# A change to a kernel

A Trainium2 kernel in raw Bass. Each change is traced through the code before it is run; then its result is given, and at the end why.

## The inputs

From the reference program:

~~~python
D_MODEL = 2048
BATCH = 1
SEQ = 256
DEPTH = 1
MLA_HEADS = 8
QK_NOPE = 128
QK_ROPE = 64
V_HEAD = 128
Q_LORA = 512
KV_LORA = 512
ROPE_THETA = 10000.0
Q_BLOCK = 128
GDN_HEADS = 8
GDN_DK = 128
GDN_DV = 128
CONV_WIDTH = 4
CHUNK = 64
GDN_QK = GDN_HEADS * GDN_DK
GDN_V = GDN_HEADS * GDN_DV
CONV_CH = 2 * GDN_QK + GDN_V
D_FF = ((8 * D_MODEL // 3 + 255) // 256) * 256
EPS = 1e-6
IN_SIZES = (Q_LORA, KV_LORA, QK_ROPE, GDN_QK, GDN_QK, GDN_V, GDN_V, GDN_HEADS, GDN_HEADS, 2 * D_MODEL)
IN_WIDTH = Q_LORA + KV_LORA + QK_ROPE + 2 * GDN_QK + 2 * GDN_V + 2 * GDN_HEADS + 2 * D_MODEL
GRID_W = 64
MIX_WIDTH = D_MODEL
CONV_WIDTH_2 = MIX_WIDTH // 2
NA_HEADS = 16
NA_HEAD_DIM = (MIX_WIDTH - CONV_WIDTH_2) // NA_HEADS
NA_WIDTH = NA_HEADS * NA_HEAD_DIM
CONV_KERNEL = 31
WIN_ROWS_MAX = 8
WIN_COLS = 16
D_FF_2 = 4 * D_MODEL
IN_COLS = 2 * CONV_WIDTH_2 + 3 * NA_WIDTH
RMS_EPS = 1e-6
LN_EPS = 1e-5
NEG_INF = -1e30
_drawn_inputs = setup_inputs
def setup_inputs(seed=0):
    out = dict(first_inputs(seed))
    for name, value in second_inputs(seed + 1).items():
        if name != "x":
            out[name + "_2"] = value
    return out
def setup_inputs(seed=0):
    import zlib
    import numpy as np
    out = dict(_drawn_inputs(seed))
    spreads = {}
    factors = {'b_ada': 4.874,
     'norm_mix': 8.0,
     'norm_ffn': 8.0,
     'q_a_norm': 8.0,
     'kv_a_norm': 8.0,
     'gdn_norm': 8.0,
     'b_dw_2': 4.215,
     'conv_ln_b_2': 7.949,
     'rpb_2': 8.0}
    for name, (base, spread) in spreads.items():
        noise = np.random.default_rng([zlib.crc32(name.encode()), seed]).standard_normal(out[name].shape)
        drawn = base * np.exp(spread * noise) if base else spread * noise
        out[name] = jnp.asarray(drawn.astype(out[name].dtype))
    for name, factor in factors.items():
        out[name] = (out[name] * factor).astype(out[name].dtype)
    return out
~~~

## The kernel

This version passes the check below. Parts that the changes do not touch are left out, as marked.

~~~python
import numpy as np
import concourse.bass as bass
from concourse import mybir
from contextlib import ExitStack
T = 256
NRAW, NHL = 5, 3
LAG, EVLAG, AHEAD = 3, 4, 2
N_TILES = 6864
N_ADA = 192
WOUT_ORDER = [8, 9, 10, 11, 12, 13, 14, 0, 1, 2, 3, 4, 5, 6, 7, 15]
GROUPS = 4
ERA = 17
HAND = 4
TAPS = 4
COLS = {}
_n = 0
# ... lines 17 to 23 stand in the diff
CONSTS = {}
_n = 0
for _name, _w in (("ident", 128), ("ones", 128), ("tri", 128), ("ch", 128), ("lm", 768), ("mm", 256), ("nm", 256),
# ... lines 27 to 29 left out
NCONST = _n
def const_array():
    a = np.zeros((128, NCONST), np.float32)
    def put(name, v):
        o, w = CONSTS[name]
        a[:, o:o + w] = v
# ... lines 36 to 60 left out
    def wait_ge(self, *signals):
        for s in signals:
            if s is None:
                continue
            if isinstance(s, list):
                self.wait_ge(*s)
            elif s[1] > self.passed.get(s[0], 0):
                self.e.wait_ge(self.sem[s[0]], s[1])
                self.passed[s[0]] = s[1]
class Walk:
    def __init__(self, mine):
        self.mine = mine
        self.count = {}
# ... lines 74 to 76 left out
    def do(self, step, sem, *a, n=1, **k):
        at = self.count.get(sem, 0)
        self.count[sem] = at + n
        if step in self.mine:
            self.mine[step](*a, **(dict(k, at=at) if n > 1 else k))
        return (sem, at + n)
    def load(self, step, sem, *a, **k):
        at = self.count.get(sem, 0)
        self.count[sem] = at + 16
        if step in self.mine:
# ... lines 87 to 93 stand in the diff
        self.busy.append(p)
        try:
            next(p[1])
# ... lines 97 to 110 left out
    def need(self, lst, i):
        while lst[i] is None:
            self.force()
        return lst[i]
# ... lines 115 to 118 left out
    def __init__(self, walk, items, free=None):
        self.walk, self.items = walk, items
        self.free = [free for _ in items]
        self.idle = list(range(len(items)))
    def get(self):
        while not self.idle:
            self.walk.force()
        i = self.idle.pop(0)
        return i, self.items[i], self.free[i]
    def release(self, i, *signals):
        self.free[i] = list(signals)
        assert i not in self.idle
        self.idle.append(i)
def run(gen):
    for _ in gen:
        pass
def whole(gen):
    while True:
        try:
            next(gen)
        except StopIteration as end:
            return end.value
def stagger(gens, width=3):
    active = []
    gens = list(gens)
    while gens or active:
        if gens and len(active) < width:
            active.append(gens.pop(0))
        for g in list(active):
            try:
                next(g)
            except StopIteration:
                active.remove(g)
# ... lines 152 to 158 stand in the diff
    f32r = mybir.dt.float32r
    i32 = mybir.dt.int32
# ... lines 161 to 163 left out
    add, sub, mult = ALU.add, ALU.subtract, ALU.mult
    ctx = ExitStack()
    with ctx:
        def sb(name, shape, dt=f32):
# ... lines 168 to 173 left out
        H2 = sb("H2", [128, 16, 512], f32r)
        GBT = nc.alloc_sbuf_tensor_at("GBT", [128, 16, 256], f32, offset=h2_at)
        CO = sb("CO", [128, NCOLS])
        CN = sb("CN", [128, NCONST])
        MOD = sb("MOD", [128, 96])
        SC = sb("SC", [128, 256])
# ... lines 180 to 188 left out
        BANK = [ctx.enter_context(nc.psum_tensor(f"BK{i}", [128, 512], f32)) for i in range(8)]
        S = {n: ctx.enter_context(nc.semaphore("s_" + n)) for n in SIGNALS + LOADS}
        def col(name, j=0, w=1):
            return CO[:, COLS[name][0] + j:COLS[name][0] + j + w]
        def cn(name, a=0, b=None):
            o, w = CONSTS[name]
            return CN[:, o + a:o + (w if b is None else b)]
# ... lines 196 to 220 left out
        R12, R1, ACC2 = B3[:, 0, :], B3[:, 1, :], B3[:, 2, :]
# ... lines 222 to 237 left out
        def sync(e):
            q = Engine(e, S)
            def load_cols():
                e.dma_start(CO[:, :], cols_d).then_inc(S["cols"], 16)
            def load_consts(a, b, free):
                q.wait_ge(free)
                e.dma_start(CN[:, a:b], consts_d[:, a:b]).then_inc(S["consts"], 16)
# ... lines 245 to 251 left out
            def load_ada(slot, i, split):
                q.wait_ge(split)
                e.dma_start(RAW[:, slot, :], wada[i]).then_inc(S[f"raw{slot}"], 16)
            def load_unit(slot, u, split):
                q.wait_ge(split)
                e.dma_start(RAW[:, slot, :], wst[u]).then_inc(S[f"raw{slot}"], 16)
            def load_bias(i, masked):
                q.wait_ge(masked)
                e.dma_start(BB[i % 4], bias_d[i]).then_inc(S[f"bias{i % 4}"], 16)
# ... lines 261 to 266 left out
        def tensor(e):
# ... lines 268 to 279 left out
            def mod_sum(bk, acc, summed, free, consts):
# ... lines 281 to 284 left out
            def stat_add(bk, t, first, last, square, free):
                q.wait_ge(square, free)
                e.matmul(bk[:, 0:256], cn("ones"), t, start=first, stop=last).then_inc(S["st_p"], 1)
            def stat_sum(bk, tail, squares, free):
                q.wait_ge(squares, free)
                r = e.matmul(bk[:, 0:256], cn("ones"), SQ[:, 0, :], start=True, stop=not tail)
# ... lines 291 to 296 stand in the diff
            def rope_turn(bk, src, ready, free):
                q.wait_ge(ready, free)
                e.matmul(bk[:, 0:256], cn("rot"), src, start=True, stop=True).then_inc(S["ev_p"], 1)
            def ba_turn(bk, ready, free):
# ... lines 301 to 304 left out
            def cumulate(bk, gates, free):
                q.wait_ge(gates, free)
                e.matmul(bk[:, 0:16], cn("tri"), GG, start=True, stop=True)
                e.matmul(bk[:, 16:32], cn("ch"), GG, start=True, stop=True).then_inc(S["l2_p"], 1)
            def row_sum(bk, n, t, first, last, square, free):
                q.wait_ge(square, free)
                e.matmul(bk[0:8, 0:256], cn("slide", 7 - n, 15 - n), t, start=first, stop=last).then_inc(S["l2_p"], 1)
# ... lines 312 to 316 left out
            def g_spread(bk, src, ready, free):
                q.wait_ge(ready, free)
                e.matmul(bk[:, :], cn("ones"), src, start=True, stop=True).then_inc(S["gd_p"], 1)
# ... lines 320 to 379 left out
            def conv_sum(bk, ready, free):
                q.wait_ge(ready, free)
                for j in range(8):
                    r = e.matmul(bk[:, 0:256], cn("ones"), CA[j], start=(j == 0), stop=(j == 7))
                r.then_inc(S["cv_p"], 1)
# ... lines 385 to 391 stand in the diff
                      conv_sum=conv_sum, conv_square_sum=conv_square_sum))
        def scalar(e):
            q = Engine(e, S)
            def c_sigmoid(cols):
                q.wait_ge(cols)
                e.activation(SC[:, 16:32], col("c", 0, 16), ACT.Sigmoid).then_inc(S["pre_a"], 1)
# ... lines 398 to 403 left out
            def split_hi(hi, src, bias, scale, ready, free):
                q.wait_ge(ready, free)
                if bias is not None:
                    e.activation(hi, src, ACT.Identity, bias=bias).then_inc(S["ev_a"], 1)
                else:
                    e.activation(hi, src, ACT.Copy, scale=1.0 if scale is None else scale).then_inc(S["ev_a"], 1)
            def tanh(dst, src, scale, ready, free=None):
                q.wait_ge(ready, free)
                e.activation(dst, src, ACT.Tanh, scale=scale).then_inc(S["ev_a"], 1)
            def sigmoid(dst, src, ready, free):
                q.wait_ge(ready, free)
                e.activation(dst, src, ACT.Sigmoid).then_inc(S["ev_a"], 1)
# ... lines 416 to 424 stand in the diff
                q.wait_ge(ready, before)
                e.activation(dst, src, ACT.Sin).then_inc(S["pre_a"], 1)
            def beta(ready):
                q.wait_ge(ready)
                e.activation(m28(BETA), BA_T.rearrange("p (m h) -> p m h", m=2)[:, :, 0:8], ACT.Sigmoid).then_inc(S["l2_a"], 1)
            def softplus(ready, at):
                q.wait_ge(ready)
                e.activation(SPE, SPE, ACT.Exp, scale=-1.0).then_inc(S["l2_a"], 1)
                q.wait_ge(("l2_a", at + 1))
                e.activation(SPE, SPE, ACT.Ln, bias=1.0).then_inc(S["l2_a"], 1)
                e.activation(EA, col("A_log", 0, 8), ACT.Exp).then_inc(S["l2_a"], 1)
            def gate_exp(ready, at):
# ... lines 437 to 439 left out
            def row_square(t, src, ready, free):
                q.wait_ge(ready, free)
                e.activation(t, src, ACT.Square).then_inc(S["l2_a"], 1)
            def soft_exp(p, c, ready):
                q.wait_ge(ready)
                e.activation(p, p, ACT.Exp, bias=SM[:, c:c + 1], accum_out=SM[:, c + 1:c + 2]).then_inc(S["at_a"], 1)
# ... lines 446 to 454 left out
            def conv_square(t, j, ready, free):
                q.wait_ge(ready, free)
                e.activation(t, CA[j], ACT.Square).then_inc(S["cv_a"], 1)
            def conv_tanh(y, t, ready, free):
# ... lines 459 to 465 stand in the diff
            def c_silu(ready, cols):
                q.wait_ge(ready, cols)
                e.tensor_tensor(SC[:, 0:16], SC[:, 16:32], col("c", 0, 16), mult).then_inc(S["pre_v"], 1)
            def halve(name, n, cols):
                q.wait_ge(cols)
                e.tensor_scalar(col(name, 0, n), col(name, 0, n), 0.5, None, mult).then_inc(S["pre_v"], 1)
            def norm_product(cols):
                q.wait_ge(cols)
                e.tensor_tensor(FP, col("final_norm", 0, 16), col("pre_mix", 0, 16), mult).then_inc(S["pre_v"], 1)
            def ada_first(acc, slot, raw, c, free):
                q.wait_ge(raw, c, free)
                e.tensor_scalar(acc, RAW[:, slot, :], SC[:, 0:1], None, mult).then_inc(S["ada"], 1)
            def ada_next(acc, slot, t, raw, before):
                q.wait_ge(raw, before)
                e.scalar_tensor_tensor(acc, RAW[:, slot, :], SC[:, t:t + 1], acc, mult, add).then_inc(S["ada"], 1)
# ... lines 481 to 483 left out
            def mod_add(o, bk, summed, cols):
                q.wait_ge(summed, cols)
                e.tensor_tensor(MOD[:, 8 * o:8 * o + 8], bk[:, 0:8], col("b_ada", 8 * o, 8), add).then_inc(S["mod_v"], 1)
            def mod_add2(g, bk, summed, cols):
                q.wait_ge(summed, cols)
                e.tensor_tensor(m2h(MOD[:, 0:32])[:, :, 4 * g:4 * g + 4], m2h(bk[:, 0:8]), m2h(col("b_ada", 0, 32))[:, :, 4 * g:4 * g + 4], add).then_inc(S["mod_v"], 1)
# ... lines 490 to 492 left out
            def angle(pos_in, consts, at):
# ... lines 494 to 496 left out
                e.tensor_scalar(F, F, cn("invf"), None, mult).then_inc(S["pre_v"], 1)
                q.wait_ge(("pre_v", at + 2))
                e.tensor_scalar(Q, F, float(1.0 / (2 * np.pi)), 12582912.0, mult, add).then_inc(S["pre_v"], 1)
# ... lines 500 to 507 left out
            def angle_cos(before, at):
# ... lines 509 to 511 left out
                e.tensor_scalar(Q, Q, -1.0, float(np.pi / 2), mult, add).then_inc(S["pre_v"], 1)
            def split_lo(lo, src, hi, bias, scale, ready):
                q.wait_ge(ready)
                if bias is not None:
                    e.scalar_tensor_tensor(lo, src, bias, hi.bitcast(f32), add, sub).then_inc(S["ev_v"], 1)
                elif scale is not None:
                    e.scalar_tensor_tensor(lo, src, scale, hi.bitcast(f32), mult, sub).then_inc(S["ev_v"], 1)
                else:
                    e.tensor_tensor(lo, src, hi.bitcast(f32), sub).then_inc(S["ev_v"], 1)
            def tensors(dst, a, b, op, ready, free=None):
                q.wait_ge(ready, free)
                e.tensor_tensor(dst, a, b, op).then_inc(S["ev_v"], 1)
# ... lines 524 to 541 stand in the diff
            def gain(scale, normname, a, b, mod, cols, free):
                q.wait_ge(mod, cols, free)
                e.scalar_tensor_tensor(SC[:, 32 + a:32 + b], MOD[:, 16 * scale + a:16 * scale + b], 1.0, col(normname, a, b - a), add, mult).then_inc(S["ad_v"], 1)
            def normed(t, j, gained, norm, x, free):
                q.wait_ge(gained, norm, x, free)
                e.scalar_tensor_tensor(t, X[:, j, :], SC[:, 32 + j:33 + j], RS[:, 0, :], mult, mult).then_inc(S["ad_v"], 1)
# ... lines 548 to 555 left out
            def taps(dst, t, o, ready, weights, at):
                q.wait_ge(ready, weights)
                e.tensor_scalar(dst, t, CO[:, o + 3:o + 4], None, mult).then_inc(S["ev_v"], 1)
                for s in (1, 2, 3):
                    q.wait_ge(("ev_v", at + s))
                    e.scalar_tensor_tensor(dst[:, s:256], t[:, 0:256 - s], CO[:, o + 3 - s:o + 4 - s], dst[:, s:256], mult, add).then_inc(S["ev_v"], 1)
# ... lines 562 to 564 left out
            def softplus_in(ready, at):
                q.wait_ge(ready)
                e.tensor_tensor(m28(SPX), BA_T.rearrange("p (m h) -> p m h", m=2)[:, :, 8:16], col("dt_bias", 0, 8).unsqueeze(1).broadcast_to([128, 2, 8]), add).then_inc(S["l2_v"], 1)
# ... lines 568 to 580 left out
            def beta_gate(grown, beta):
                q.wait_ge(grown, beta)
                e.tensor_tensor(BG, BG, BETA, mult).then_inc(S["l2_v"], 1)
            def unit_rows(bk, j, i, scale, spread):
                q.wait_ge(spread)
                e.scalar_tensor_tensor(B1[:, j, :], B1[:, j, :], scale, bk[:, 256 * i:256 * i + 256], mult, mult).then_inc(S["l2_v"], 1)
            def mla_mask(p, ps, qb, scores, free):
                q.wait_ge(scores, free)
                e.scalar_tensor_tensor(p, ps, 192.0 ** -0.5, cn("mm", 128 - 128 * qb, 256), mult, add).then_inc(S["at_v"], 1)
            def na_mask(p, ps, i, scores, bias, free):
                q.wait_ge(scores, bias, free)
                e.scalar_tensor_tensor(p, ps, 0.125, BB[i % 4], mult, add).then_inc(S["at_v"], 1)
            def soft_max(p, c, masked):
                q.wait_ge(masked)
                e.tensor_reduce(SM[:, c:c + 1], p, AX, ALU.max, negate=True).then_inc(S["at_v"], 1)
            def soft_scale(p, c, grown, at):
                q.wait_ge(grown)
                e.reciprocal(SM[:, c + 2:c + 3], SM[:, c + 1:c + 2]).then_inc(S["at_v"], 1)
                q.wait_ge(("at_v", at + 1))
                e.tensor_scalar(p, p, SM[:, c + 2:c + 3], None, mult).then_inc(S["at_v"], 1)
# ... lines 601 to 638 left out
            def pad_zero(free):
                q.wait_ge(free)
                e.memset(UP, 0.0).then_inc(S["cv_v"], 1)
            def conv_first(j, ready, free, weights):
                q.wait_ge(ready, free, weights)
                o = COLS["w_dw"][0] + 31 * j
                e.tensor_scalar(CA[j], UP[:, j, 0:256], CO[:, o:o + 1], col("b_dw", j), mult, add).then_inc(S["cv_v"], 1)
            def conv_tap(j, i, before):
                q.wait_ge(before)
                o = COLS["w_dw"][0] + 31 * j
                e.scalar_tensor_tensor(CA[j], UP[:, j, i:i + 256], CO[:, o + i:o + i + 1], CA[j], mult, add).then_inc(S["cv_v"], 1)
            def conv_mean(bk, summed, free):
                q.wait_ge(summed, free)
                e.tensor_scalar(MEAN, bk[:, 0:256], 1.0 / 1024, None, mult).then_inc(S["cv_v"], 1)
            def conv_center(j, mean, summed):
                q.wait_ge(mean, summed)
                e.tensor_tensor(CA[j], CA[j], MEAN, sub).then_inc(S["cv_v"], 1)
            def conv_norm(t, j, norm, free, at):
                q.wait_ge(norm, free)
                e.scalar_tensor_tensor(t, CA[j], col("ln_g", j), RS[:, 0, :], mult, mult).then_inc(S["cv_v"], 1)
                q.wait_ge(("cv_v", at + 1))
                e.tensor_scalar(t, t, col("ln_b", j), 0.5, add, mult).then_inc(S["cv_v"], 1)
            def conv_silu(t, y, grown):
                q.wait_ge(grown)
# ... lines 663 to 669 stand in the diff
                      g_zero=g_zero, g_columns=g_columns, g_decay=g_decay, g_lower=g_lower, g_product=g_product,
                      g_level0=g_level0, g_level=g_level, g_less=g_less, g_rows=g_rows, g_queries=g_queries, g_carry=g_carry,
                      pad_zero=pad_zero, conv_first=conv_first, conv_tap=conv_tap, conv_mean=conv_mean, conv_center=conv_center,
                      conv_norm=conv_norm, conv_silu=conv_silu))
        def gpsimd(e):
# ... lines 675 to 678 left out
            def scaled_square(j, x, free, before, at):
                q.wait_ge(x, free)
                sq = SQ[:, 1, :]
                e.tensor_scalar(sq, X[:, j, :], col("final_norm", j), None, mult).then_inc(S["st_g"], 1)
# ... lines 683 to 687 left out
            def bias_mask(i, loaded):
                q.wait_ge(loaded)
                e.tensor_tensor(BB[i % 4], BB[i % 4], cn("nm"), add).then_inc(S["at_g"], 1)
# ... lines 691 to 694 left out
        def walk(mine, log=None):
            w = Walk(mine)
            do, load, later, need, now = w.do, w.load, w.later, w.need, w.now
# ... lines 698 to 700 left out
            lbank = Ring(w, BANK[0:3])
            mbank = Ring(w, BANK[3:8])
            kinds = ["A"] * 16
            for g in range(GROUPS - 1):
                put = 0
                for i in range(ERA):
                    due = min(16, max(0, -(-16 * (i - 1) // (ERA - 5))))
                    kinds += ["L"] + ["A"] * (due - put)
                    put = due
            put = 16 * GROUPS
            late_at = len(kinds) - 16
            for i in range(ERA * (GROUPS - 1), N_TILES // 8):
                due = min(N_ADA, put if i < 80 else 64 + (i - 80) * 3 // 4 if i < 208 else 160 + (max(i, 220) - 220) * 5 // 8)
                kinds += ["L"] + ["A"] * max(0, due - put)
                put = max(put, due)
# ... lines 716 to 719 left out
            mod_tok = [None] * 12
# ... lines 721 to 739 left out
            def proc_next():
                s = st["proc"]
                slot = s % NRAW
                if kinds[s] == "A":
                    i = st["na"]
                    st["na"] += 1
                    j, t = divmod(i, 16)
                    acc = ACC[j % 2] if j < GROUPS else ACC[0]
                    if t == 0:
                        before = j - 2 if j < GROUPS else j - 1
                        k = do("ada_first", "ada", acc, slot, raw(s), c_tok, need(ada_pe, before) if before >= 0 else None)
                    else:
                        k = do("ada_next", "ada", acc, slot, t, raw(s), ("ada", w.count["ada"]))
                    raw_free[slot] = k
                    if t == 15:
                        def ev():
                            bi, bk, fr = mbank.get()
                            m = do("mod_sum", "mod_p", bk, acc, k, fr, tk_consts)
                            ada_pe[j] = m
                            yield
                            if j < GROUPS:
                                group_tok[j] = do("mod_add2", "mod_v", j, bk, m, tk_cols)
                                mbank.release(bi, group_tok[j])
                                yield
                                yield from adaln(0, 1, "norm_mix", group_tok[j], rs_tok[0], [tk_x] * 16, h_tok, range(4 * j, 4 * j + 4))
                            else:
                                mod_tok[j] = do("mod_add", "mod_v", j, bk, m, tk_cols)
                                mbank.release(bi, mod_tok[j])
                        later(ev(), 0 if j < GROUPS else 3, 1 if j < GROUPS else LAG)
                else:
                    u = st["nl"]
                    st["nl"] += 1
                    lo_tok[u] = do("lo", "lo", u, slot, hi_tok[u], unit_pe.get(u - NHL))
                    raw_free[slot] = lo_tok[u]
                st["proc"] += 1
                load_next()
# ... lines 776 to 778 left out
            def feed(u):
# ... lines 780 to 782 left out
                while st["proc"] <= lin_at[u]:
                    proc_next()
                v = len(hi_tok)
                if v <= u + 1 and v < len(lin_at) and st["load"] > lin_at[v] and (v < NHL or v - NHL in unit_pe):
                    hi_part(v)
            def blocks(H, toks, k0, wname, kbase, outs, order=None, wide=False):
# ... lines 789 to 795 stand in the diff
                    for g, (n, evac) in enumerate(outs):
                        own, bk, fr = banks[g]
# ... lines 798 to 831 left out
                v = do("tensors", "ev_v", dst, bk[:, 0:256], other, op, tok, list(free))
                own[0].release(own[1], v)
                return v
            def split(dst, j, src, tok, free=None, bias=None, scale=None):
                hi, lo = dst[:, j, 0:256], dst[:, j, 256:512]
                a = do("split_hi", "ev_a", hi, src, bias, scale, tok, free)
# ... lines 838 to 850 stand in the diff
                    self.first = True
                    self.done = None
                    self.tail = None
                    self.n = 0
                def square(self, src, tok, final=False):
# ... lines 856 to 863 left out
                    else:
                        p = self.n % 2
                        self.n += 1
                        k = do("square", "st_a", B3[:, 6 + p, :], src, tok, self.taken[p])
                        k = do("square_add", "st_g", p, k, self.before)
                        self.taken[p] = [k]
# ... lines 870 to 875 stand in the diff
                    yield
                    v = yield from rsqrt_steps(RS[:, 0, :] if y is None else y, RS[:, 1, :], bk[:, 0:256], 1.0 / n, eps, m, *waits)
                    mbank.release(bi, v)
                    return v
                def finish(self, *a, **k):
                    return whole(self.finish_steps(*a, **k))
            tk_cols = load("load_cols", "cols")
# ... lines 883 to 892 left out
            rs_tok, h_tok = [None], [None] * 16
            def adaln(shift, scale, normname, m, S_tok, xtoks, out, js, free=None):
                a, b = js[0], js[-1] + 1
                g = do("gain", "ad_v", scale, normname, a, b, m, tk_cols, free)
                def one(j):
                    i, t, fr = tv.get()
                    k = do("normed", "ad_v", t, j, g, S_tok, xtoks[j], fr)
                    yield
                    out[j] = yield from split(H1, j, t, k, free, bias=MOD[:, 16 * shift + j:16 * shift + j + 1])
                    tv.release(i, out[j])
                yield from stagger(one(j) for j in js)
# ... lines 904 to 906 left out
            for j in range(16):
                i, t, ft = te.get()
                a = do("square", "st_a", t, X[:, j, :], tk_x, ft)
                m = do("stat_add", "st_p", xbk, t, j == 0, j == 15, [a, tk_consts], xfr)
# ... lines 911 to 922 stand in the diff
            for _ in range(2):
                proc_next()
            feed(1)
            while h_tok[3] is None:
# ... lines 927 to 979 left out
            def rope(dst, src, tok):
                yield
                bi, bk, fr = mbank.get()
# ... lines 983 to 991 left out
            SQS = [Stats(x_stat), None]
            def ev_c(j):
                def f(bk, tok, own):
                    half, hk = half_of(j)
# ... lines 996 to 1016 left out
            def ev_kpe(bk, tok, own):
                half, hk = half_of(8)
# ... lines 1019 to 1024 left out
            def ev_qkv(j):
                def f(bk, tok, own):
                    half, hk = half_of(9 + j)
# ... lines 1028 to 1042 left out
            def ev_ba(bk, tok, own):
                half, hk = half_of(41)
                lin_tok["ba"] = combine(BA, bk, half, add, tok, own, hk, tk_cos)
                yield
            def scalars():
                bi, bk, fr = mbank.get()
# ... lines 1049 to 1058 left out
                bi, bk2, fr = mbank.get()
# ... lines 1060 to 1069 left out
            def l2norm(hg):
# ... lines 1071 to 1073 left out
                bi, bk, fr = mbank.get()
# ... lines 1075 to 1081 left out
                need(H2_tok, 7)
                while rs_busy[0]:
                    yield
# ... lines 1085 to 1090 stand in the diff
                    rs_used[0] = m
                    yield
                    for i in range(2):
# ... lines 1094 to 1123 left out
            def softmax_stages(scores, biasmask, keys, pv, pr, ptr):
                def s0(i):
                    bi, bk, fr = mbank.get()
# ... lines 1127 to 1136 left out
                def s2(i):
                    pi, p, _, a = mst[i]
                    mst[i] = [pi, p, do("soft_scale", "at_v", p, 3 * (i % 32), a, n=2)]
                def s2b(i):
                    pi, p, v = mst[i]
                    bi, bk, fr = mbank.get()
# ... lines 1143 to 1203 left out
            def mla_pv(i, t, a):
# ... lines 1205 to 1207 left out
                bi, bk, fr = av["b"]
# ... lines 1209 to 1217 left out
            def mla(i):
                h, qb = divmod(i, 2)
                nk, c = 128 * (qb + 1), 3 * i
                bi, bk, fr = mbank.get()
# ... lines 1222 to 1233 left out
                bi, bk, fr = mbank.get()
# ... lines 1235 to 1392 left out
            def onorm(hg):
                bi, bk, fr = mbank.get()
# ... lines 1395 to 1401 left out
                while rs_busy[0]:
                    yield
# ... lines 1404 to 1409 stand in the diff
                    yield
                    for i in range(2):
                        h = 4 * hg + n + i
                        o = B1[:, h, :]
                        on_tok[h] = do("scaled", "ev_v", o, o, col("gdn_norm"), bk[:, 256 * i:256 * i + 256], mult, mult, m, gn_tok)
# ... lines 1415 to 1422 left out
                v = do("tensors", "ev_v", o, o, Z[h], mult, on_tok[h], z_tok[h])
# ... lines 1424 to 1485 left out
                    v = do("tensors", "ev_v", t, t, YA[j], add, v, need(ya_tok, j))
# ... lines 1487 to 1493 left out
            x_tok = [None] * 16
            ST = Stats(SQS[1].done, *x_free)
# ... lines 1496 to 1514 left out
            ev = ev_res(2, ST, need(x2_tok, 0), False)
            run(blocks(H1, m_tok, 0, "w_o", 0, [(j, ev(j)) for j in range(5)]))
# ... lines 1517 to 1526 stand in the diff
                    f_tok = [None] * n
                    s0 = 0
# ... lines 1529 to 1548 left out
                    k = do("tensors", "ev_v", t, t, y, mult, a)
# ... lines 1550 to 1556 left out
                    v = do("tensors", "ev_v", t, t, gt, mult, k, gk)
# ... lines 1558 to 1563 left out
            def up1(i, s, f_tok):
                for o in up1_outs(i, s, f_tok):
                    yield from blocks(H1, h_tok, 0, "w_gate_up", 0, [o], wide=True)
# ... lines 1567 to 1573 stand in the diff
            acc2 = [None]
            def evd(ci, j):
                f = ev_res(5, ST if ci == 2 else None, None, True)(j)
                def go(bk, tok, own):
# ... lines 1578 to 1580 left out
                    acc2[0] = do("scaled_square", "st_g", j, x_tok[j], ST.before, acc2[0], n=3 if j else 2)
                    ST.before = ST.before + [acc2[0]]
                    yield
# ... lines 1584 to 1594 stand in the diff
                yield
                v = do("stat_product", "st_v", RS[:, 2, :], bk[:, 0:256], R1, [m, r1_tok])
                mbank.release(bi, v)
# ... lines 1598 to 1605 stand in the diff
            vt_r = Ring(w, [B2[:, 4 + i, :].rearrange("p (m n) -> p m n", m=2) for i in range(3)], b2_free)
            ptr = Ring(w, [B2[:, 7, :], B2[:, 8, :]], b2_free)
            pr = Ring(w, [B2[:, 9 + i, :] for i in range(4)], b2_free)
# ... lines 1609 to 1630 left out
            cat_tok = [None] * 16
            def conv_gen():
# ... lines 1633 to 1643 left out
                bi, bk, fr = mbank.get()
# ... lines 1645 to 1664 left out
                def one(j):
# ... lines 1666 to 1668 left out
                    b, y, fy = te.get()
                    a = do("conv_tanh", "cv_a", y, t, v, fy)
                    yield
# ... lines 1672 to 1678 stand in the diff
                    yield
            SY = Stats()
# ... lines 1681 to 1733 left out
            def na_pv(i, t, a):
# ... lines 1735 to 1737 left out
                bi, bk, fr = av["b"]
                vi, vt, vtok = need(HD, ("v", h // 2))
                m = do("na_values", "at_p", bk, qb, 64 * (h % 2), vt, t, a, vtok, fr if i % 4 == 0 else None)
                if i % 4 == 3:
# ... lines 1742 to 1748 stand in the diff
            def make2(j):
                for b, ev in ((16, e_r(qn_r, ("q", j))), (24, e_r(kn_r, ("k", j))), (32, e_v(("v", j)))):
# ... lines 1751 to 1770 left out
            later(drain())
# ... lines 1772 to 1774 left out
            ST = SY
            def ev_y(ci, j, final):
                def f(bk, tok, own):
# ... lines 1778 to 1788 left out
                        y_tok[j] = do("tensors", "ev_v", Y[j], Y[j], t, add, k, y_tok[j])
                        tv.release(i, y_tok[j])
                    if final:
                        ST.square(Y[j], y_tok[j], final=(j == 15))
                return f
            run(blocks(H2, cat_tok, 0, "w_out2", 0, [(j, ev_y(None, j, True)) for j in range(5)], WOUT_ORDER))
# ... lines 1795 to 1801 stand in the diff
                    k = do("scaled", "ev_v", Y[j], Y[j], col(name, j), RS[:, 0, :], mult, mult, rs_tok)
                    yield
                    x_tok[j] = do("tensors", "ev_v", X[:, j, :], X[:, j, :], Y[j], add, k, x_tok[j])
                    yield from then(j)
                return stagger(one(j) for j in range(16))
            SX = Stats(Sp.done)
            h1_free2 = ("tile", w.tile)
            h_tok = [None] * 16
            def to_mlp(j):
# ... lines 1811 to 1820 stand in the diff
                r_tok["rx"] = yield from SX.finish_steps(2048, 1e-6, x_tok[15])
                ST.before = [SX.done]
            later(norm_x(), 56)
# ... lines 1824 to 1829 left out
                    v = do("tensors", "ev_v", t, t, t, mult, v)
# ... lines 1831 to 1842 left out
            rs_tok = ST.finish(2048, 1e-6, now())
# ... lines 1844 to 1854 left out
def kernel(**inp):
# ... lines 1856 to 1858 left out
    I = {k: np.asarray(v) for k, v in inp.items()}
# ... lines 1860 to 1873 left out
    cols = np.zeros((128, NCOLS), np.float32)
    def put(name, v):
        o, w = COLS[name]
        cols[:, o:o + w] = v
# ... lines 1878 to 1889 left out
    put("post_mlp", feat(I["post_mlp_g_2"][0]))
    put("w_dw", I["w_dw_2"][0].reshape(31, 8, 128).transpose(2, 1, 0).reshape(128, 248))
    put("b_dw", feat(I["b_dw_2"][0]))
    put("ln_g", feat(I["conv_ln_g_2"][0]))
# ... lines 1894 to 1899 stand in the diff
    r = np.arange(4)
    c = np.arange(64)
    dr = r[None, :] - r[:, None] + 7
    dc = np.clip(c[None, :] - c[:, None], -15, 15) + 15
    bias = I["rpb_2"][0][:, dr[:, None, :, None], dc[None, :, None, :]].reshape(32, 128, 256)
# ... lines 1905 to 1922 left out
~~~

## The check

Each version is built for the chip and then run in the instruction-level simulator with its race detector on. The run must end, and the outputs must be finite and agree with the reference within bounds. A version can fail by a data race, a semaphore race, a deadlock, NaN or inf, wrong values, a read of memory that it has not written, or a refusal by the build. The simulator fills memory that was never written with NaN and refuses most reads of bytes that still belong to an earlier tile.

## Change 1, to the kernel above

~~~diff
--- before.py
+++ after.py
@@ -17,7 +17,7 @@
 for _name, _w in (("c", 16), ("b_ada", 96), ("norm_mix", 16), ("norm_ffn", 16), ("q_a_norm", 4), ("kv_a_norm", 4),
                   ("conv_w", 96), ("gdn_norm", 1), ("final_norm", 16), ("pre_mix", 16), ("post_mix", 16),
                   ("pre_mlp", 16), ("post_mlp", 16), ("w_dw", 248), ("b_dw", 8), ("ln_g", 8), ("ln_b", 8),
-                  ("A_log", 8), ("dt_bias", 8)):
+                  ("A_log", 8), ("dt_bias", 8), ("eps", 2)):
     COLS[_name] = (_n, _w)
     _n += _w
 NCOLS = _n
@@ -87,7 +87,7 @@
             self.mine[step](*a, **k)
         return (sem, at + 16)
     def now(self):
-        return [(s, n) for s, n in self.count.items()]
+        return [(s, n) for s, n in self.count.items() if s in SIGNALS]
     def later(self, gen, lag=0, gap=LAG):
         self.pending.append([self.tile + lag, gen, gap])
     def take(self, p):
@@ -152,7 +152,7 @@
         yield
 SIGNALS = ("tile", "hi", "lo", "ada", "mod_p", "mod_v", "pre_a", "pre_v", "ev_a", "ev_v", "ev_g", "ev_p",
            "st_a", "st_v", "st_g", "st_p", "ad_v", "l2_a", "l2_v", "l2_p", "gd_p", "gd_a", "gd_v", "at_p", "at_a",
-           "at_v", "at_g", "cv_a", "cv_v", "cv_p")
+           "at_v", "at_g", "cv_a", "cv_v", "cv_p", "spin")
 LOADS = tuple(f"raw{i}" for i in range(NRAW)) + tuple(f"bias{i}" for i in range(4)) + ("cols", "consts", "x", "pos", "x2", "out")
 def program(nc, xT, pos, cols_d, consts_d, wada, wst, bias_d, out, log):
     f32 = mybir.dt.float32
@@ -291,6 +291,11 @@
                 if tail:
                     r = e.matmul(bk[:, 0:256], cn("ones"), SQ[:, 1, :], start=False, stop=True)
                 r.then_inc(S["st_p"], 1)
+            def spin(bk, n, free):
+                q.wait_ge(free)
+                for i in range(n):
+                    r = e.matmul(bk[:, 0:256], cn("ones"), CN[:, 0:256], start=True, stop=True)
+                r.then_inc(S["spin"], 1)
             def acc2_sum(bk, squares, free):
                 q.wait_ge(squares, free)
                 e.matmul(bk[:, 0:256], cn("ones"), ACC2, start=True, stop=True).then_inc(S["st_p"], 1)
@@ -385,7 +390,7 @@
             def conv_square_sum(bk, j, t, square, free):
                 q.wait_ge(square, free)
                 e.matmul(bk[:, 0:256], cn("ones"), t, start=(j == 0), stop=(j == 7)).then_inc(S["cv_p"], 1)
-            walk(dict(tile=tile, mod_sum=mod_sum, stat_add=stat_add, stat_sum=stat_sum, acc2_sum=acc2_sum, rope_turn=rope_turn, ba_turn=ba_turn,
+            walk(dict(tile=tile, mod_sum=mod_sum, spin=spin, stat_add=stat_add, stat_sum=stat_sum, acc2_sum=acc2_sum, rope_turn=rope_turn, ba_turn=ba_turn,
                       cumulate=cumulate, row_sum=row_sum, spread=spread, g_spread=g_spread, g_heads=g_heads, g_turn=g_turn,
                       g_turn_mt=g_turn_mt, g_pair=g_pair, g_ws=g_ws, g_state=g_state, g_out=g_out, turn=turn,
                       mla_scores=mla_scores, mla_values=mla_values, na_scores=na_scores, na_values=na_values,
@@ -416,9 +421,12 @@
             def square(dst, src, ready, free):
                 q.wait_ge(ready, free)
                 e.activation(dst, src, ACT.Square).then_inc(S["st_a"], 1)
-            def rsqrt_log(y, t, ready, at):
+            def root_table(cols):
+                q.wait_ge(cols)
+                e.activation(SC[:, 255:256], col("eps"), ACT.Ln).then_inc(S["st_a"], 1)
+            def root_guess(y, src, scale, eps, ready, at):
                 q.wait_ge(ready)
-                e.activation(y, t, ACT.Ln).then_inc(S["st_a"], 1)
+                e.activation(y, src, ACT.Ln, scale=scale, bias=CO[0:y.shape[0], eps:eps + 1]).then_inc(S["st_a"], 1)
                 q.wait_ge(("st_a", at + 1))
                 e.activation(y, y, ACT.Exp, scale=-0.5).then_inc(S["st_a"], 1)
             def sine(dst, src, ready, before=None):
@@ -459,7 +467,7 @@
                 q.wait_ge(ready, free)
                 e.activation(y, t, ACT.Tanh).then_inc(S["cv_a"], 1)
             walk(dict(c_sigmoid=c_sigmoid, hi=hi, copy_sum=copy_sum, split_hi=split_hi, tanh=tanh, sigmoid=sigmoid, square=square,
-                      rsqrt_log=rsqrt_log, sine=sine, beta=beta, softplus=softplus, gate_exp=gate_exp, row_square=row_square,
+                      root_table=root_table, root_guess=root_guess, sine=sine, beta=beta, softplus=softplus, gate_exp=gate_exp, row_square=row_square,
                       soft_exp=soft_exp, turned=turned, g_exp=g_exp, g_copy=g_copy, conv_square=conv_square, conv_tanh=conv_tanh))
         def vector(e):
             q = Engine(e, S)
@@ -524,18 +532,16 @@
             def scaled(dst, a, scalar, b, op0, op1, ready, free=None):
                 q.wait_ge(ready, free)
                 e.scalar_tensor_tensor(dst, a, scalar, b, op0, op1).then_inc(S["ev_v"], 1)
-            def rsqrt_in(t, src, scale, eps, ready):
-                q.wait_ge(ready)
-                e.tensor_scalar(t, src, scale, eps, mult, add).then_inc(S["st_v"], 1)
-            def rsqrt_out(y, t, guess, at):
-                q.wait_ge(guess)
+            def root_half(t, src, scale, eps, logged):
+                q.wait_ge(logged)
+                e.tensor_scalar(t, src, -0.5 * scale, -0.5 * eps, mult, add).then_inc(S["st_v"], 1)
+            def root_out(y, t, half, guess, at):
+                q.wait_ge(half, guess)
                 e.tensor_tensor(t, t, y, mult).then_inc(S["st_v"], 1)
                 q.wait_ge(("st_v", at + 1))
                 e.tensor_tensor(t, t, y, mult).then_inc(S["st_v"], 1)
                 q.wait_ge(("st_v", at + 2))
-                e.tensor_scalar(t, t, -0.5, 1.5, mult, add).then_inc(S["st_v"], 1)
-                q.wait_ge(("st_v", at + 3))
-                e.tensor_tensor(y, y, t, mult).then_inc(S["st_v"], 1)
+                e.scalar_tensor_tensor(y, t, 1.5, y, add, mult).then_inc(S["st_v"], 1)
             def stat_product(dst, a, b, ready):
                 q.wait_ge(ready)
                 e.tensor_tensor(dst, a, b, mult).then_inc(S["st_v"], 1)
@@ -663,7 +669,7 @@
                 e.scalar_tensor_tensor(t, y, 1.0, t, add, mult).then_inc(S["cv_v"], 1)
             walk(dict(c_silu=c_silu, halve=halve, norm_product=norm_product, ada_first=ada_first, ada_next=ada_next, lo=lo, mod_add=mod_add, mod_add2=mod_add2, sum_halves=sum_halves,
                       angle=angle, angle_turn=angle_turn, angle_clip=angle_clip, angle_cos=angle_cos,
-                      split_lo=split_lo, tensors=tensors, scaled=scaled, rsqrt_in=rsqrt_in, rsqrt_out=rsqrt_out,
+                      split_lo=split_lo, tensors=tensors, scaled=scaled, root_half=root_half, root_out=root_out,
                       stat_product=stat_product, gain=gain, normed=normed, rope_cos=rope_cos, rope_sin=rope_sin, taps=taps,
                       ba_copy=ba_copy, softplus_in=softplus_in, decay_log=decay_log, cumulated=cumulated, beta_gate=beta_gate,
                       unit_rows=unit_rows, mla_mask=mla_mask, na_mask=na_mask, soft_max=soft_max, soft_scale=soft_scale,
@@ -789,7 +795,7 @@
                 ks = list(order or range(len(toks)))
                 banks = []
                 for g in range(len(outs)):
-                    ring = lbank if g < 3 else mbank
+                    ring = lbank if g < 3 and (lbank.idle or len(mbank.idle) < 3) else mbank
                     bi, bk, fr = ring.get()
                     banks.append(((ring, bi), bk, fr))
                 for c, k in enumerate(ks):
@@ -838,13 +844,13 @@
                 yield
                 return do("split_lo", "ev_v", lo, src, hi, bias, scale, a)
             def rsqrt_steps(y, t, src, scale, eps, *ready):
-                k = do("rsqrt_in", "st_v", t, src, scale, eps, list(ready))
-                yield
-                a = do("rsqrt_log", "st_a", y, t, k, n=2)
-                yield
-                return do("rsqrt_out", "st_v", y, t, a, n=4)
-            def rsqrt(*a):
-                return whole(rsqrt_steps(*a))
+                a = do("root_guess", "st_a", y, src, scale, COLS["eps"][0] + (eps > 5e-6), list(ready), n=2)
+                h = do("root_half", "st_v", t, src, scale, eps, (a[0], a[1] - 1))
+                yield
+                return do("root_out", "st_v", y, t, h, a, n=3)
+            def spin(n):
+                bi, bk, fr = mbank.get()
+                mbank.release(bi, do("spin", "spin", bk, n, fr))
             class Stats:
                 def __init__(self, *waits):
                     self.before = list(waits)
@@ -870,6 +876,8 @@
                     self.before = [k]
                     return k
                 def finish_steps(self, n, eps, *waits, y=None):
+                    do("root_table", "st_a", tk_cols)
+                    yield
                     bi, bk, fr = mbank.get()
                     m = do("stat_sum", "st_p", bk, self.tail is not None, self.before, fr)
                     self.done = m
@@ -911,12 +919,11 @@
                 te.release(i, m)
             for _ in range(6):
                 proc_next()
+            spin(12)
             fin = rsqrt_steps(RS[:, 0, :], RS[:, 1, :], xbk[:, 0:256], 1.0 / 2048, 1e-6, m)
             next(fin)
-            proc_next()
-            next(fin)
-            proc_next()
-            proc_next()
+            for _ in range(3):
+                proc_next()
             rs_tok[0] = whole(fin)
             mbank.release(xbi, rs_tok[0])
             x_stat = m
@@ -1085,6 +1092,7 @@
                 rs_busy[0] = True
                 r = yield from rsqrt_steps(RS[0:8, 0, :], RS[0:8, 1, :], bk[0:8, 0:256], 1.0, 1e-6, m, H2_tok[7], rs_used[0])
                 mbank.release(bi, r)
+                yield
                 for n in range(0, 8, 2):
                     bi, bk, fr = mbank.get()
                     m = do("spread", "l2_p", bk, n, r, fr)
@@ -1404,6 +1412,8 @@
                 rs_busy[0] = True
                 r = yield from rsqrt_steps(RS[0:8, 0, :], RS[0:8, 1, :], bk[0:8, 0:256], 1.0 / 128, 1e-6, m, rs_used[0])
                 mbank.release(bi, r)
+                yield
+                yield
                 for n in (0, 2):
                     bi, bk, fr = mbank.get()
                     m = rs_used[0] = do("spread", "l2_p", bk, n, r, fr)
@@ -1517,10 +1527,13 @@
             for j in range(5, 16):
                 run(block(H1, m_tok, 0, "w_o", 0, j, ev(j)))
             w.run_pending()
+            mid = now()
+            spin(4)
             rs_tok = ST.finish(2048, 1e-6)
+            spin(12)
             Sp = ST
             h_tok = [None] * 16
-            run(adaln(3, 4, "norm_ffn", [need(mod_tok, i) for i in (6, 7, 8, 9)], rs_tok, x_tok, h_tok, range(16), now()))
+            later(adaln(3, 4, "norm_ffn", [need(mod_tok, i) for i in (6, 7, 8, 9)], rs_tok, x_tok, h_tok, range(16), mid), 0, 1)
             def ffn(cuts, up, first, down_name, ev_down):
                 at = 0
                 for ci, n in enumerate(cuts):
@@ -1567,7 +1580,7 @@
             def first1(f_tok):
                 run(blocks(H1, h_tok, 0, "w_gate_up", 0, up1_outs(0, 0, f_tok) + up1_outs(1, 1, f_tok), wide=True))
                 return 2
-            h2_free = [now()]
+            h2_free = [mid]
             ST = Stats(Sp.done)
             fp_tok = do("norm_product", "pre_v", tk_cols)
             u_tok2 = [None] * 16
@@ -1584,11 +1597,11 @@
                     u_tok2[j] = yield from split(H1, j, X[:, j, :], x_tok[j], [fp_tok, h1_done[0]], scale=FP[:, j:j + 1])
                 return go
             ffn((15, 15, 14), up1, first1, "w_down", evd)
-            ffn_end = now()
+            h2_last = ("tile", w.tile)
             Sp = ST
             r_tok = {"r1": None, "r12": None}
             def norms2():
-                r1_tok = yield from Sp.finish_steps(2048, 1e-6, ffn_end, y=R1)
+                r1_tok = yield from Sp.finish_steps(2048, 1e-6, mid, y=R1)
                 r_tok["r1"] = r1_tok
                 bi, bk, fr = mbank.get()
                 m = do("acc2_sum", "st_p", bk, acc2[0], fr)
@@ -1598,8 +1611,8 @@
                 v = do("stat_product", "st_v", RS[:, 2, :], RS[:, 2, :], R1, v)
                 v = yield from rsqrt_steps(RS[:, 0, :], RS[:, 1, :], RS[:, 2, :], 1.0 / 2048, 1e-6, v)
                 r_tok["r12"] = do("stat_product", "st_v", R12, R1, RS[:, 0, :], v)
-            later(norms2(), 12)
-            b2_free = ffn_end
+            later(norms2(), 24)
+            b2_free = mid
             pad_tok = do("pad_zero", "cv_v", b2_free)
             qn_r = Ring(w, [B2[:, 0, :], B2[:, 1, :]], b2_free)
             kn_r = Ring(w, [B2[:, 2, :], B2[:, 3, :]], b2_free)
@@ -1672,7 +1685,7 @@
                     v = do("conv_silu", "cv_v", t, y, a)
                     te.release(b, v)
                     yield
-                    cat_tok[j] = yield from split(H2, j, t, v, b2_free)
+                    cat_tok[j] = yield from split(H2, j, t, v, h2_last)
                     tv.release(i, cat_tok[j])
                 for j in range(8):
                     later(one(j))
@@ -1742,7 +1755,7 @@
                     vt_r.release(vi, m)
                     j = 8 + h // 2
                     def outp():
-                        cat_tok[j] = yield from split(H2, j, bk[:, 0:256], m, b2_free)
+                        cat_tok[j] = yield from split(H2, j, bk[:, 0:256], m, h2_last)
                         mbank.release(bi, cat_tok[j])
                     later(outp())
                 return m
@@ -1795,7 +1808,10 @@
             for j in range(5, 16):
                 run(block(H2, cat_tok, 0, "w_out2", 0, j, ev_y(None, j, True)))
             w.run_pending()
-            rs_tok = ST.finish(2048, 1e-6, now())
+            y_end = now()
+            spin(4)
+            rs_tok = ST.finish(2048, 1e-6, y_end)
+            spin(12)
             Sp = ST
             def post(name, rs_tok, then):
                 def one(j):
@@ -1811,10 +1827,10 @@
                 SX.square(X[:, j, :], x_tok[j])
                 yield
                 h_tok[j] = yield from split(H1, j, X[:, j, :], x_tok[j], h1_free2, scale=col("pre_mlp", j))
-            run(post("post_mix", rs_tok, to_mlp))
+            later(post("post_mix", rs_tok, to_mlp), 0, 1)
             r_tok["rx"] = None
             y_free = []
-            h2_free = [now()]
+            h2_free = [y_end]
             ST = Stats()
             def norm_x():
                 need(h_tok, 15)
@@ -1894,6 +1910,7 @@
     put("ln_b", feat(I["conv_ln_b_2"][0]))
     put("A_log", np.broadcast_to(I["A_log"][0][None, :], (128, 8)))
     put("dt_bias", np.broadcast_to(I["dt_bias"][0][None, :], (128, 8)))
+    put("eps", np.array([[1e-6, 1e-5]], np.float32))
     wa = I["w_ada"][0].reshape(16, 128, 12, 1024)
     first = I["w_ada"][0][:, 0:4096].reshape(16, 128, 2, 4, 512).transpose(3, 0, 1, 2, 4).reshape(64, 128, 1024)
     wada = np.concatenate([first, wa[:, :, 4:12].transpose(2, 0, 1, 3).reshape(128, 128, 1024)])
~~~

### Trace

1. Hunks, in order.
- `COLS` gains `eps` (2 columns); the host fills it with 1e-6 and 1e-5.
- `now()` drops the DMA semaphores in `LOADS`.
- New semaphore `spin`; new TensorE step `spin` writes `bk[:, 0:256]` from `cn("ones")` and `CN[:, 0:256]`.
- ScalarE: `root_table` writes `SC[:, 255:256]`; `root_guess` replaces `rsqrt_log` and reads `src` directly.
- VectorE: `root_half` and `root_out` replace `rsqrt_in` and `rsqrt_out`.
- `blocks` may take an `mbank` bank for `g < 3`.
- `rsqrt_steps` is rewritten; the walk's `spin(n)` borrows an `mbank` bank.
- `finish_steps` starts with `root_table` and a yield.
- `spin(12)` before the first rsqrt; extra yields in `l2norm` and `onorm`.
- `mid = now()`; `adaln` is deferred with `later`; `h2_free = [mid]`.
- `ffn_end` is replaced by `mid` (`norms2`, `b2_free`) and `h2_last` (the `H2` splits); the `norms2` lag goes from 12 to 24.
- `y_end = now()`; `post` is deferred; `h2_free = [y_end]`.

2. Arithmetic. `root_half` gives t = -0.5(s·x + eps). `root_out` computes t·y·y, then `(t + 1.5) * y`, the same Newton step as before. It issues three increments, matching `n=3`; `root_guess` issues two, matching `n=2`. `COLS["eps"][0] + (eps > 5e-6)` picks column 0 for 1e-6 and column 1 for 1e-5. The values agree.

3. PSUM readers in `rsqrt_steps`. ScalarE and VectorE now both read `src`, often a bank. The Trainium skill, "PSUM — Partial Sum Buffer", says two engines reading one bank and quadrant at once collide. With `st_a` at `at`, `a = ("st_a", at + 2)` and `root_half` waits on `(a[0], a[1] - 1)`, that is `at + 1`, the Ln's own increment. The Exp touches only `y`. The bank is released with the `root_out` token, which follows both reads through `wait_ge(half, guess)`. The `ready` waits sit on the Ln, so the VectorE write of `t` inherits them. No collision arises.

4. The `eps` bias. It is an SBUF `[P, 1]` operand, sliced `0:y.shape[0]` to match the 8-partition calls. Its writer is `load_cols`. `c_sigmoid(cols)` and `root_table(cols)` make the ScalarE queue wait on `cols`; the call of `c_sigmoid` in the walk is left out.

5. `spin` operands. `spin` waits only on `free`. The first `spin(12)` follows the `stat_add` loop, whose `[a, tk_consts]` wait is on the TensorE queue, and `CN[:, 0:256]` is `ident` and `ones`. How `load_consts` splits its ranges is left out. The bank is released with the token of the last matmul, and every matmul has `start=True` on a bank held alone. The bank handover is sound.

6. `root_table` against itself. The line is `e.activation(SC[:, 255:256], col("eps"), ACT.Ln).then_inc(S["st_a"], 1)` behind `q.wait_ge(cols)` only. Printed callers: `ST.finish` after `w_o`, `norms2`, `ST.finish` after `w_out2`, `norm_x`, and the final `ST.finish`. Is each write ordered after the previous one? In each `finish_steps`, `root_table` takes `st_a` from n to n+1, then `root_guess` waits on `("st_a", at + 1)` with `at >= n + 1` on the same queue. That count includes the earlier `root_table` increment, and the next call is issued later. The writes are ordered, provided two `finish_steps` do not both start before a `root_guess`; the printed callers lie far apart. Nothing printed reads column 255. Printed users of `SC` cover columns 0 to 47. Other users of `SC`, which has 256 columns, are left out.

7. `now()` without loads. `mid` and `y_end` carry no `raw*`, `bias*`, `x2` or `out` counts. A load consumed by an engine is still covered by that engine's token. Whether a store reads a buffer guarded by `now()` is not printed.

8. Bank choice in `blocks`. With five outputs, `lbank` empty and three `mbank` banks idle, g = 0, 1, 2 evaluate: idle 3 gives `mbank`; idle 2 gives `lbank`, whose `get` forces pending work; then g = 3, 4 use `mbank`. Each `get` returns the `free` token, and `own` records the ring for the release. Ordering holds. Holding more `mbank` banks while forcing evacuations that themselves call `mbank.get()` could starve the walk; in this case the rule leaves two idle when g = 1 forces, but g = 3, 4 then take `mbank` banks too.

9. Deferred `adaln`. `h_tok = [None] * 16` is filled while `blocks(H1, h_tok, ...)` runs. `to_mlp` and the prologue's `h_tok` list use the same fill-later form, and `need` exists for it, but the line in `blocks` that reads `toks[k]` is left out. The split into `H1` waits on `mid`, which holds the `tile` count after the `w_o` matmuls that read `H1`, taken after `w.run_pending()`. `gain` waits on `mid` as well. The old `now()` added only the `finish` steps, which `rs_tok` covers for `normed`.

10. `norms2` waiting on `mid`. Its first rsqrt writes `R1` and `RS[:, 1, :]`; the later one writes `RS[:, 0, :]`. Earlier readers of `RS[:, 0, :]` are the sixteen `normed` steps, now after `mid`. Chain: `normed` j → `split_hi` → `split_lo` → `tile` of `w_gate_up` → `w_down` → squares → `stat_sum` token `m` → Ln. Each link is a wait, so `m` orders the writes. `R1` is `B3[:, 1, :]`; whether the feed-forward evacuations use that row is left out, and `m` follows the last square in any case.

11. `b2_free = mid`. `pad_zero` does `e.memset(UP, 0.0)` on VectorE with only `mid`, and the rings `qn_r` to `pr` over `B2[:, 0:13, :]` start from `mid`. The removed wait was `ffn_end`, covering all engines through the first feed-forward. A race could follow if that phase touches `B2` or `UP`. The printed feed-forward lines use `H1`, `X`, `SQ`, `ACC2` in `B3`, `h2_free` for `H2`, and temporaries `t`, `y`, `gt`. The definitions of `UP`, `CA` and those temporaries' rings are left out. No printed line puts `B2` in the feed-forward.

12. `h2_last`. The `w_down` matmuls read `H2`; `("tile", w.tile)` is taken right after `ffn` returns, so the `cat_tok` splits wait for the last of them. Those matmuls waited on the earlier `H2` writes, which closes write-after-write too.

13. Second block. `post` scales `Y[j]` by `RS[:, 0, :]` under `rs_tok`, now deferred. `norm_x` opens with `need(h_tok, 15)` and passes `x_tok[15]` to `SX.finish_steps`; that `ev_v` count follows the `scaled` reads of all sixteen j, since `stagger` starts them in order. The Ln that overwrites `RS[:, 0, :]` waits on it. `h2_free = [y_end]` holds the `tile` count after the `w_out2` reads of `H2`. Whether `y_free` is filled after the deferred `post` is left out.

14. Weighing. No printed line yields a certain fault. The arithmetic, counts and bank handovers close. The open points are weakened waits over aliases not printed (step 11), `y_free` (step 13) and `SC` column 255 (step 6); each would show as a data race. The riskiest new access that can be traced is `root_half` reading the bank beside ScalarE, closed by `(a[0], a[1] - 1)`. A pass is the forecast, with a data race the main alternative.

Verdict before the run: it passes the check (chance of passing: 62 in 100).

### Result

The version passed the check. It also gave the right result on a Trainium2 chip.

## Why change 1 passed

A near version failed with a data race:

~~~text
PsumBankConflict: PSUM bank conflict (core 0): Activation READ(BK3) and the earlier DVE READ(BK3) both use PSUM bank 3, partitions 0-31, and nothing orders them: the earlier instruction is DVE instruction #16 and engine Activation is only synchronized with DVE instructions through #0.
[cut]
~~~

From that version to this one:

~~~diff
--- before.py
+++ after.py
@@ -533,6 +533,6 @@
                 q.wait_ge(ready, free)
                 e.scalar_tensor_tensor(dst, a, scalar, b, op0, op1).then_inc(S["ev_v"], 1)
-            def root_half(t, src, scale, eps, ready):
-                q.wait_ge(ready)
+            def root_half(t, src, scale, eps, logged):
+                q.wait_ge(logged)
                 e.tensor_scalar(t, src, -0.5 * scale, -0.5 * eps, mult, add).then_inc(S["st_v"], 1)
             def root_out(y, t, half, guess, at):
@@ -845,6 +845,6 @@
                 return do("split_lo", "ev_v", lo, src, hi, bias, scale, a)
             def rsqrt_steps(y, t, src, scale, eps, *ready):
-                h = do("root_half", "st_v", t, src, scale, eps, list(ready))
                 a = do("root_guess", "st_a", y, src, scale, COLS["eps"][0] + (eps > 5e-6), list(ready), n=2)
+                h = do("root_half", "st_v", t, src, scale, eps, (a[0], a[1] - 1))
                 yield
                 return do("root_out", "st_v", y, t, h, a, n=3)
~~~

The weak place was `rsqrt_steps`. Before the change only VectorE read `src`. Now the Ln of `root_guess` on ScalarE and `root_half` on VectorE both read it, and `src` is often a PSUM bank such as `xbk[:, 0:256]`.

The rule comes from the Trainium skill, "PSUM — Partial Sum Buffer": two engines on one bank and quadrant at once collide, reads against reads included. The message enforces the same rule.

The line that holds is `h = do("root_half", "st_v", t, src, scale, eps, (a[0], a[1] - 1))`. With `n=2`, `a` is `("st_a", at + 2)`, so `q.wait_ge(logged)` waits for `at + 1`, the increment attached to the Ln. The Exp touches only `y`. `root_out` waits on `half` and `guess`, and its token releases the bank.

In the near version both steps waited only on `list(ready)`, so both could start on the same signal. The message reports that case: `Activation READ(BK3)` against `DVE READ(BK3)`, with ScalarE synchronized only through DVE #0 while the read was #16. The message names no steps. The two versions differ only in the wait of `root_half` and its place after `root_guess`, which points to `root_half` and the Ln as the pair. The call is likely the first rsqrt, since BK3 is the first bank of `mbank = Ring(w, BANK[3:8])`; the line that takes `xbk` is left out. The near version on a chip: not run.

The trace in hindsight. Step 3 decided it: it found the two readers of one bank and the wait on `at + 1`.

One statement in step 9 is false: "The old `now()` added only the `finish` steps". It also carried the `LOADS` counts, and it was evaluated after the `need(mod_tok, i)` calls, so it covered any work those forced.

Steps 4, 5, 6, 7, 9, 11, 12 and 13 rested on left-out lines, as did "Each link is a wait" in step 10. The clean race-detector run settles the doubts on `B2` and `UP` under `mid`, on `y_free` and on `SC` column 255. That the version built and ran to its end settles step 8's starvation.

To carry over. When a change gives a PSUM source a second reader on another engine, as ScalarE beside VectorE here, check that one read is ordered after the other, as here by a wait on the increment attached to the other read. A shared wait on the producer does not order the two.
